# A change to a kernel

A Trainium2 kernel in Tile for eight cores. Each change is traced through the code before it is run; then its result is given, and at the end why.

## The inputs

From the reference program:

~~~python
D_MODEL = 1024
BATCH = 1
SEQ = 256
DEPTH = 2
GRID_W = 64
CTX_LEN = 256
M_HEADS = 4
M_DQK = 128
M_DV = 256
M_CHUNK = 64
M_QK = M_HEADS * M_DQK
M_V = M_HEADS * M_DV
M_GATES = 2 * 2 * M_HEADS
A_HEADS = 8
A_KV_HEADS = 2
A_GROUP = A_HEADS // A_KV_HEADS
A_HD = 128
A_Q = A_HEADS * A_HD
A_KV = A_KV_HEADS * A_HD
Q_BLOCK = 128
ROPE_THETA = 10000.0
C_WIDTH = D_MODEL
CONV_K = 3
D_FF = 4 * D_MODEL
N_MOD = 6
EPS = 1e-6
COL_SIZES = (M_QK, M_QK, M_V, M_V, M_GATES, A_Q, A_KV, A_KV, C_WIDTH, C_WIDTH, C_WIDTH, D_MODEL, D_MODEL, D_MODEL)
IN_COLS = sum(COL_SIZES)
kernel_name = 'hybrid_mlstm_gqa_shortconv_prefix_block'
_drawn_inputs = setup_float32
def setup_float32(seed: int = 0) -> dict:
    key = jax.random.key(0)
    ks = jax.random.split(key, 24)
    nrm = jax.random.normal
    f32 = jnp.float32
    ib = 0.1 * nrm(ks[8], (DEPTH, 2, 1, M_HEADS), f32)
    fb = 3.0 + jnp.linspace(0.0, 3.0, M_HEADS, dtype=f32)[None, None, None, :] + 0.1 * nrm(ks[9], (DEPTH, 2, 1, M_HEADS), f32)
    return {
        'x': nrm(ks[0], (BATCH, SEQ, D_MODEL), f32),
        'c': nrm(ks[1], (BATCH, D_MODEL), f32),
        'ctx': nrm(ks[2], (BATCH, CTX_LEN, D_MODEL), f32),
        'c_ctx': nrm(ks[3], (D_MODEL,), f32),
        'w_ada': nrm(ks[4], (DEPTH, D_MODEL, N_MOD * D_MODEL), f32) * (0.5 * D_MODEL ** -0.5),
        'b_ada': 0.02 * nrm(ks[5], (DEPTH, N_MOD * D_MODEL), f32),
        'norm1': 1.0 + 0.05 * nrm(ks[6], (DEPTH, D_MODEL), f32),
        'norm2': 1.0 + 0.05 * nrm(ks[7], (DEPTH, D_MODEL), f32),
        'w_in': nrm(ks[10], (DEPTH, D_MODEL, IN_COLS), f32) * D_MODEL ** -0.5,
        'mlstm_gate_b': jnp.concatenate([ib, fb], axis=2),
        'mlstm_norm': 1.0 + 0.05 * nrm(ks[11], (DEPTH, M_V), f32),
        'q_norm': 1.0 + 0.05 * nrm(ks[12], (DEPTH, A_HD), f32),
        'k_norm': 1.0 + 0.05 * nrm(ks[13], (DEPTH, A_HD), f32),
        'conv_w': nrm(ks[14], (DEPTH, CONV_K, C_WIDTH), f32) * CONV_K ** -0.5,
        'w_proj_m': nrm(ks[15], (DEPTH, M_V, D_MODEL), f32) * M_V ** -0.5,
        'w_proj_a': nrm(ks[16], (DEPTH, A_Q, D_MODEL), f32) * A_Q ** -0.5,
        'w_proj_c': nrm(ks[17], (DEPTH, C_WIDTH, D_MODEL), f32) * C_WIDTH ** -0.5,
        'w_out': nrm(ks[18], (DEPTH, D_MODEL, D_MODEL), f32) * D_MODEL ** -0.5,
        'w_up': nrm(ks[19], (DEPTH, D_MODEL, D_FF), f32) * D_MODEL ** -0.5,
        'w_down': nrm(ks[20], (DEPTH, D_FF, D_MODEL), f32) * D_FF ** -0.5,
        'final_norm': 1.0 + 0.05 * nrm(ks[21], (D_MODEL,), f32),
    }
def setup_float32(seed=0):
    import zlib
    import numpy as np
    out = dict(_drawn_inputs(seed))
    spreads = {}
    factors = {'mlstm_norm': 8.0, 'q_norm': 8.0, 'k_norm': 8.0}
    for name, (base, spread) in spreads.items():
        noise = np.random.default_rng([zlib.crc32(name.encode()), seed]).standard_normal(out[name].shape)
        drawn = base * np.exp(spread * noise) if base else spread * noise
        out[name] = __import__('jax').numpy.asarray(drawn.astype(out[name].dtype))
    for name, factor in factors.items():
        out[name] = (out[name] * factor).astype(out[name].dtype)
    return out
def setup_inputs():
    return {k: jnp.asarray(v).astype(jnp.bfloat16) for k, v in setup_float32(0).items()}
~~~

## The kernel

This version passes the check below. Parts that the changes do not touch are left out, as marked.

~~~python
import numpy as np
import concourse.bass as bass
from concourse import mybir
BF = mybir.dt.bfloat16
F32 = mybir.dt.float32
I32 = mybir.dt.int32
AF = mybir.ActivationFunctionType
OP = mybir.AluOpType
AX = mybir.AxisListType
EPS = 1e-6
COL = dict(mq=0, mk=512, mv=1024, mo=2048, mg=3072, aq=3088, ak=4112, av=4368,
           u=4624, gb=5648, gc=6672, ga=7696, gB=8720, gC=9744)
GROUPS = [list(range(8))]
# ... lines 14 to 39 left out
class K:
# ... lines 41 to 62 left out
    def sb(self, shape, dt, name, tag=None, bufs=None):
        kw = {}
        if bufs:
            kw["bufs"] = bufs
        return self.pool.tile(shape, dt, name=name, tag=tag or name, **kw)
# ... lines 68 to 72 left out
    def rsqrt(self, src, shape, scale, name):
        v = self.nc.vector
        x = self.sb(shape, F32, name + "x", tag="nwx", bufs=2)
        y = self.sb(shape, F32, name + "y", tag="nwy", bufs=2)
        t = self.sb(shape, F32, name + "t", tag="nwt", bufs=2)
        v.tensor_scalar(x[:], src, scale, EPS, op0=OP.mult, op1=OP.add)
        v.tensor_scalar(t[:].bitcast(I32), x[:].bitcast(I32), 1, None, op0=OP.logical_shift_right)
        v.tensor_scalar(y[:].bitcast(I32), t[:].bitcast(I32), -1.0, MAGIC, op0=OP.mult, op1=OP.add)
        for _ in range(2):
            v.scalar_tensor_tensor(t[:], y[:], -0.5, y[:], op0=OP.mult, op1=OP.mult)
            v.tensor_tensor(t[:], t[:], x[:], op=OP.mult)
            v.scalar_tensor_tensor(y[:], t[:], 1.5, y[:], op0=OP.add, op1=OP.mult)
        return y
# ... lines 86 to 99 left out
        with tc.tile_pool(name="sb", bufs=1) as self.pool, \
# ... lines 101 to 111 left out
    def load_win(self, l, names, gate=None):
        nc, ins, wp, pid = self.nc, self.ins, self.wp, self.pid
        w = ins["w_in"]
        W = self.W
        def src(c0, off, n):
            return w[l, :, bass.ds(off + c0, n)].rearrange("(k p) c -> p k c", p=128)
        for nm in names:
            n = dict(mg=16, mv=256, mo=256, at=384).get(nm, 128)
            W[nm] = wp.tile([128, 8, n], BF, name=f"w{nm}{l}", tag="w" + nm)
            if nm == "mg":
                self.ld(W[nm][:], w[l, :, 3072:3088].rearrange("(k p) c -> p k c", p=128), gate)
            elif nm == "at":
                kv = (pid // 4) * 128
                for j, (sn, off) in enumerate((("aq", pid * 128), ("ak", kv), ("av", kv))):
                    self.ld(W["at"][:, :, j * 128:(j + 1) * 128], src(COL[sn], off, 128), gate)
            elif nm[0] == "m":
                self.ld(W[nm][:], src(COL[nm], self.head * n, n), gate)
            else:
                self.ld(W[nm][:], src(COL[nm], pid * 128, 128), gate)
    def load_post(self, l, names, gate=None):
        nc, ins, wp, pid = self.nc, self.ins, self.wp, self.pid
        W = self.W
        for nm in names:
            if nm[0] == "p":
                W[nm] = wp.tile([128, 8, 128], BF, name=f"w{nm}{l}", tag="w" + nm)
                src = ins["w_proj_" + nm[1]][l, :, bass.ds(pid * 128, 128)].rearrange("(k p) c -> p k c", p=128)
            elif nm == "out":
                W[nm] = wp.tile([128, 1024], BF, name=f"wout{l}", tag="wout")
                src = ins["w_out"][l, bass.ds(pid * 128, 128), :]
            elif nm == "up":
                W[nm] = wp.tile([128, 8, 512], BF, name=f"wup{l}", tag="wup")
                src = ins["w_up"][l, :, bass.ds(pid * 512, 512)].rearrange("(k p) c -> p k c", p=128)
            else:
                W[nm] = wp.tile([128, 4, 1024], BF, name=f"wdown{l}", tag="wdown")
                src = ins["w_down"][l, bass.ds(pid * 512, 512), :].rearrange("(j p) c -> p j c", p=128)
            self.ld(W[nm][:], src, gate)
    def load_ada(self, l, c0, n, parts, gate=None):
        o = 0
        for t in parts:
            m = t.shape[2]
            self.ld(t, self.ins["w_ada"][l, :, bass.ds(self.pid * n + (c0 + o), m)].rearrange("(k p) c -> p k c", p=128), gate)
            o += m
    def mods(self, parts, bias, dst):
        n = sum(t.shape[2] for t in parts) // 128
        pm = self.psum()
        i = 0
        for t in parts:
            for u in range(t.shape[2] // 128):
                for k in range(8):
                    self.mm(pm[:, i * 2:i * 2 + 2], t[:, k, u * 128:(u + 1) * 128], self.sc[:, k, :], k == 0, k == 7, pm)
                i += 1
        m = self.sb([128, n, 2], F32, f"mods{n}")
        self.last = self.nc.vector.tensor_tensor(m[:], pm[:, 0:2 * n].rearrange("p (a b) -> p a b", b=2), bias.unsqueeze(2).to_broadcast([128, n, 2]), op=OP.add)
        self.bcast(dst, m[:], "R p a b -> S p R a b")
        return m
    def body(self):
        tc, nc, ins, pid = self.tc, self.nc, self.ins, self.pid
        sb, psum = self.sb, self.psum
        from concourse.masks import make_identity
        q, g = nc.sync, nc.gpsimd
        self.W = {}
        ENG = mybir.EngineType
        crow = sb([16, 128], BF, "crow")
        rows = sb([128, 128], BF, "rows")
        xin = [sb([128, 2, 1024], BF, f"xin{s}", tag=("P", "rSI")[s]) for s in range(2)]
        adaA = self.wp.tile([128, 8, 256], BF, name="adaA", tag="wmo")
        gbt = sb([128, 2], BF, "gbt")
# ... lines 179 to 185 stand in the diff
        self.modB1 = sb([128, 8, 6, 2], F32, "modB1")
        self.G = {}
        rope_np, mask_np = _tables()
        rope_d = nc.inline_tensor(rope_np, name="rope_tab")
        mask_d = nc.inline_tensor(mask_np, name="mask_tab")
        self.rope = sb([128, 2, 2, 128], F32, "rope")
        maskf = sb([128, 512], F32, "maskf", tag="og")
# ... lines 193 to 195 left out
        self.ordered = True
        with tc.manual_schedule(engines={ENG.PE, ENG.Activation, ENG.DVE, ENG.SP, ENG.Pool}):
            q.dma_start(out=crow[0:8, :], in_=ins["c"][0, :].rearrange("(k p) -> k p", p=128))
            q.dma_start(out=crow[8:16, :], in_=ins["c_ctx"][:].rearrange("(k p) -> k p", p=128))
            q.dma_start(out=xin[0][:], in_=ins["x"][0].rearrange("(j p) f -> p j f", p=128))
            q.dma_start(out=xin[1][:], in_=ins["ctx"][0].rearrange("(j p) f -> p j f", p=128))
            self.load_ada(0, 0, 256, [adaA[:]])
# ... lines 203 to 210 left out
            with tc.collective(replica_groups=GROUPS, shared_outs=[self.modA[:]], sems=1) as cc:
                self.cc, self.sem_i = cc, 0
# ... lines 213 to 218 left out
                for j, nm in enumerate(("q_norm", "k_norm")):
                    g.dma_start(out=qkg_b[:, :, j, :], in_=ins[nm][:, :].partition_broadcast(128))
# ... lines 221 to 223 left out
                nc.scalar.activation(sct[:], pt[:, 0:16], AF.Tanh, scale=0.5)
# ... lines 225 to 228 left out
                nc.vector.scalar_tensor_tensor(sc[:].rearrange("p k s -> p s k"), sct[:].rearrange("p (s k) -> p s k", s=2), 1.0,
                                               cc_[:].rearrange("p (s k) -> p s k", s=2), op0=OP.add, op1=OP.mult)
# ... lines 231 to 234 left out
                hs = sb([128, 4], F32, "hs4")
# ... lines 236 to 280 left out
        for d in range(2):
            g.tensor_copy(self.sel[:, d:d + 1], identf[:, 32 * d:32 * d + 1])
            g.tensor_tensor(self.selb[:, d:d + 1], identf[:, 32 * d:32 * d + 1], identf[:, 64 + 32 * d:65 + 32 * d], op=OP.add)
            g.tensor_scalar(self.nsel[:, d, :], self.selb[:, d:d + 1].to_broadcast([128, 128]), -1.0, None, op0=OP.mult)
# ... lines 285 to 288 left out
        self.ordered = False
        sc1 = self.modcol(0, 1)
        G = sb([128, 8, 2], F32, "G00")
        nc.vector.scalar_tensor_tensor(G[:], sc1, 1.0, colA[:, 8:16].unsqueeze(2).to_broadcast([128, 8, 2]), op0=OP.add, op1=OP.mult)
        sh = self.modcol(0, 0)
        B0 = {}
        for s in range(2):
            B0["xn1_%d" % s] = sb([128, 8, 256], BF, f"xn1_{s}_0", tag=f"X{s}")
        for k in range(8):
            nc.scalar.activation(B0["xn1_1"][:, k, :], px[k][:, 256:512], AF.Identity, bias=sh[:, k, 1:2], scale=G[:, k, 1:2])
            nc.vector.tensor_scalar(B0["xn1_0"][:, k, :], px[k][:, 0:256], G[:, k, 0:1], sh[:, k, 0:1], op0=OP.mult, op1=OP.add)
        self.gb = sb([128, 2], F32, "gb")
        self.ngb = sb([128, 2], F32, "ngb")
        g.tensor_copy(self.gb[:], gbt[:])
# ... lines 303 to 305 left out
        def late_setup():
            pt2 = psum(BF)
            self.tr(pt2[:, 0:128], rows[:], ident[:], pt2)
            self.cols = cols = sb([128, 128], F32, "cols")
            nc.vector.tensor_copy(cols[:, 18:28], pt2[:, 16:26])
            nc.vector.tensor_copy(cols[:, 36:44], pt2[:, 26:34])
            nc.vector.tensor_copy(cols[:, 44:74], pt2[:, 34:64])
            pxt = psum(BF)
            for k in range(8):
                self.tr(pxt[:, k * 64:(k + 1) * 64], xrow[:, k * 128:(k + 1) * 128], ident[0:64, 0:64], pxt)
            self.xres = [sb([128, 8, 32], F32, f"xres{s}") for s in range(2)]
            for s in range(2):
                nc.vector.tensor_copy(self.xres[s][:], pxt[:, 0:512].rearrange("p (k s t) -> p k s t", k=8, s=2)[:, :, s, :])
        self.late_setup = late_setup
        for nm in ("yc", "ya", "ym"):
            B0[nm] = sb([128, 8, 512], BF, f"{nm}0", tag=nm)
        adaB = self.wp.tile([128, 8, 512], BF, name="adaB", tag="wup")
# ... lines 323 to 377 stand in the diff
                xb = sb([128, 8, 16], BF, "fxb", bufs=2)
                nc.vector.tensor_tensor(xb[:], xn[:], self.cols[:, 60:68].unsqueeze(2).to_broadcast([128, 8, 16]), op=OP.mult)
                self.bcast_ap(fin[s][:].rearrange("p k (r t) -> p k r t", r=8), fin[s], xb[:], "R p k t -> S p k R t")
                pf = psum(BF)
                for k in range(8):
                    self.tr(pf[:, k * 128:(k + 1) * 128], fin[s][:, k, :], self.ident[:], pf)
                fs = sb([128, 1024], BF, "fs", bufs=2)
                nc.scalar.copy(fs[:, 0:512], pf[:, 0:512])
# ... lines 386 to 408 stand in the diff
    def bcast_ap(self, dst_ap, dst, src, pat, kind="repeat"):
        cc = self.cc
        s = cc.sems[self.sem_i]
        self.sem_i += 1
        inc = cc.remote_dma_broadcast_einops(dst_ap, src, remote_sem=s, **{kind: pat})
        cc.wait_inc(s, inc, acquire=[dst_ap])
    def modcol(self, l, j):
        if l == 0 and j < 2:
            t, o = self.modA, j * 8
        elif l == 0:
            t, o = self.modB0, (j - 2) * 8
        else:
            t, o = self.modB1, j * 8
        return t[:].rearrange("p r u s -> p (r u) s")[:, o:o + 8, :]
    def make_G(self, l, which):
        j = 0 if which == 0 else 3
        g0 = (28 if which == 0 else 44) + l * 8
        G = self.sb([128, 8, 2], F32, f"G{l}{which}")
        self.nc.vector.scalar_tensor_tensor(G[:], self.modcol(l, j + 1), 1.0, self.cols[:, g0:g0 + 8].unsqueeze(2).to_broadcast([128, 8, 2]),
                                            op0=OP.add, op1=OP.mult)
        self.G[l, which] = G
    def stat(self, x, t):
        nc = self.nc
        sq = self.sb([128, 8, 32], BF, "sq", bufs=2)
        nc.scalar.activation(sq[:, :, 0:t], x[:], AF.Square)
# ... lines 434 to 436 left out
        return self.rsqrt_act(ps[:, 0:t], [128, t], 1.0 / 1024, "st")
    def norm_ag(self, s, x, l, which, t, dst, ms=None):
        nc, sb = self.nc, self.sb
        ms = s if ms is None else ms
        bc = lambda ap: ap[:, :, ms:ms + 1].to_broadcast([128, 8, t])
        xg = sb([128, 8, 32], F32, "nxg", bufs=2)
        nc.gpsimd.tensor_tensor(xg[:, :, 0:t], x[:], bc(self.G[l, which][:]), op=OP.mult)
        r = self.stat(x, t)
        nc.vector.tensor_tensor(xg[:, :, 0:t], xg[:, :, 0:t], r[:].unsqueeze(1).to_broadcast([128, 8, t]), op=OP.mult)
        xb = sb([128, 8, t], BF, "nxb", tag=f"nxb{t}", bufs=2)
        self.last_xn = nc.vector.tensor_tensor(xb[:], xg[:, :, 0:t], bc(self.modcol(l, 0 if which == 0 else 3)), op=OP.add)
        self.bcast_ap(dst[:].rearrange("p k (r t) -> p k r t", r=8), dst, xb[:], "R p k t -> S p k R t")
    def gains(self, l):
        sb, g = self.sb, self.nc.gpsimd
# ... lines 451 to 461 left out
    def mixers(self, l, B, hooks):
        nc, tc, sb, psum, W, mm = self.nc, self.tc, self.sb, self.psum, self.W, self.mm
        full = l == 0
        ns = 2 if full else 1
        n = ns * 256
        xl, xc = B["xn1_0"], B["xn1_1"]
        seg = (xc, xl)
        v, a_, g = nc.vector, nc.scalar, nc.gpsimd
        v2 = lambda ap: ap.rearrange("p (s t) -> p s t", s=2)
        st = {}
        xo = sb([128, 8, 2, 128], BF, f"xo{l}", tag="xo")
        SI = sb([128, 2, 512], F32, f"rSI{l}", tag="rSI")
        SP, IT = SI[:, 0, :], SI[:, 1, :]
# ... lines 475 to 483 left out
        if not full:
            g.memset(ssq[:], 1.0)
        def own():
            self.last_xo = v.tensor_copy(xo[:, :, 0, :], xl[:, :, bass.ds(self.half * 128, 128)])
            if not full:
                hooks["own"]()
            if full:
                v.tensor_copy(xo[:, :, 1, :], xc[:, :, bass.ds(self.half * 128, 128)])
        def gates(i):
            if "wg" not in st:
                st["wg"] = 1
                wv = W["mg"][:].rearrange("p k (d t h) -> p k t d h", d=2, t=2)
                v.tensor_copy(wgx[:].rearrange("p k (t d m) -> p k t d m", t=2, d=2)[:, :, :, :, 0:1], wv[:, :, :, :, bass.ds(self.head, 1)])
            pg = psum()
            for k in range(8):
                mm(pg[:, 0:256], wgx[:, k, :], seg[i][:, k, :], k == 0, k == 7, pg)
            o = i * 256
            a_.activation(SP[0:1, o:o + 256], pg[64:65, 0:256], AF.Softplus, bias=self.ngb[64:65, l:l + 1], scale=-1.0)
            a_.activation(SP[32:33, o:o + 256], pg[96:97, 0:256][:, ::-1], AF.Softplus, bias=self.ngb[96:97, l:l + 1], scale=-1.0)
            v.tensor_scalar(IT[0:1, o:o + 256], pg[0:1, 0:256], self.gb[0:1, l:l + 1], None, op0=OP.add)
# ... lines 504 to 510 stand in the diff
            TA = self.TA
            a_.copy(TA[0:1, :], A[0:1, :])
            a_.copy(v2(TA[32:33, :]), v2(A[32:33, :])[:, :, ::-1])
            g.tensor_tensor(TA[64:65, :], A[0:1, :], TA[0:1, :], op=OP.subtract)
            g.tensor_tensor(v2(TA[96:97, :]), v2(A[32:33, :])[:, :, ::-1], v2(TA[32:33, :]), op=OP.subtract)
            v.tensor_tensor_scan(Q[:, 0, :], A[:], A[:], 0.0, op0=OP.max, op1=OP.max)
            v.tensor_tensor(Q[:, 1, :], NB[:], Q[:, 0, :], op=OP.subtract)
# ... lines 518 to 522 left out
            st.update(OWN=OWN)
# ... lines 524 to 527 left out
        def mk(i):
            pk = psum()
            for k in range(8):
                mm(pk[:, 0:256], W["mk"][:, k, :], seg[i][:, k, :], k == 0, k == 7, pk)
            a_.copy(kT[:, i * 256:(i + 1) * 256], pk[:, 0:256])
        def mq():
            pq = psum()
            for k in range(8):
                mm(pq[:, 0:128 * ns], W["mq"][:, k, :], xo[:, k, 0:ns, :], k == 0, k == 7, pq)
            a_.activation(qT[:, 0:ns, :], pq[:, 0:128 * ns].rearrange("p (s t) -> p s t", t=128), AF.Copy, scale=128.0 ** -0.5)
        def mv(i):
            pv = psum()
            for j in range(2):
                for k in range(8):
                    mm(pv[:, j * 256:(j + 1) * 256], seg[i][:, k, j * 128:(j + 1) * 128], W["mv"][:, k, :], k == 0, k == 7, pv)
            (a_.copy if i else v.tensor_copy)(VA[:, 2 * i:2 * i + 2, 0:256], pv[:].rearrange("p (j c) -> p j c", j=2))
# ... lines 544 to 546 left out
        def at(s):
            junk = sb([128, 128], F32, "junk")
            pa = []
            c0 = 0 if (full or s == 0) else 128
# ... lines 551 to 563 left out
            for j2 in range(2):
                for j in range(c0 // 128, 2):
                    src, r = pa[j2][:, j * 128:(j + 1) * 128], ra[:, 2 * j2 + j:2 * j2 + j + 1]
# ... lines 567 to 570 left out
            if s == 0:
                XA = sb([128, 2, 2, 128], F32, "XA")
                XB = sb([128, 2, 2, 128], F32, "XB")
                f = lambda ap: ap.rearrange("p a b (x h f) -> p (a b x) h f", x=2, h=2)
                g.tensor_tensor(f(XB[:])[:, :, 0, :], f(XN[:])[:, :, 1, :], f(self.GS[:])[:, :, 0, :], op=OP.mult)
                v.tensor_tensor(f(XB[:])[:, :, 1, :], f(XN[:])[:, :, 0, :], f(self.GS[:])[:, :, 1, :], op=OP.mult)
                v.tensor_tensor(XA[:], XN[:], self.GC[:], op=OP.mult)
                v.tensor_tensor(QK[:, 0:2], XA[:], XB[:], op=OP.add)
        def at_t():
            pt = psum(BF)
            for i in range(4):
                for j in range(2):
                    if j == 0 and not full and i >= 2:
                        continue
                    self.tr(pt[:, (j * 4 + i) * 128:(j * 4 + i + 1) * 128], QK[:, i, j, :], self.ident[:], pt)
            nq = 4 if full else 2
            v.tensor_copy(qkT[:, 0, 0:nq, :], pt[:, 0:128 * nq].rearrange("p (i t) -> p i t", t=128))
            a_.copy(qkT[:, 1], pt[:, 512:1024].rearrange("p (i t) -> p i t", t=128))
        def conv_mm():
            pgc, pu, pgb = psum(), psum(), psum()
            for nm, p in (("gc", pgc), ("u", pu), ("gb", pgb)):
                for i in range(ns):
                    for k in range(8):
                        mm(p[:, i * 256:(i + 1) * 256], W[nm][:, k, :], (xl, xc)[i][:, k, :], k == 0, k == 7, p)
            sv2 = lambda p: p[:, 0:n].rearrange("p (s t) -> p s t", t=256)
            gcs = sb([128, 2, 256], F32, "gcs")
            a_.copy(gcs[:, 0:ns, :], sv2(pgc))
            cu = self.keep([128, 2, 258], F32, "cu")
            if l == 0:
                g.memset(cu[:], 0.0)
            v.tensor_tensor(cu[:, 0:ns, 1:257], sv2(pu), gcs[:, 0:ns, :], op=OP.mult)
            cw = lambda kk: self.cols[:, 68 + 3 * l + kk:69 + 3 * l + kk]
            ct = sb([128, 2, 256], F32, "ctmp")
            a_.activation(ct[:, 0:ns, :], cu[:, 0:ns, 1:257], AF.Copy, scale=cw(1))
            v.scalar_tensor_tensor(ct[:, 0:ns, :], cu[:, 0:ns, 0:256], cw(0), ct[:, 0:ns, :], op0=OP.mult, op1=OP.add)
# ... lines 606 to 612 stand in the diff
            mx = sb([128, 4], F32, "mx")
            den = sb([128, 4], F32, "den")
            kTf = qkT[:, 1].rearrange("p i t -> p (i t)")
            for i in range(4 if full else 2):
                s0, nk = (0, 512) if i < 2 else (256, 256)
                if i == 3:
                    off = 256
# ... lines 620 to 624 left out
                v.tensor_reduce(mx[:, i:i + 1], pv_, axis=AX.X, op=OP.max)
                v.tensor_scalar(mx[:, i:i + 1], mx[:, i:i + 1], -sc, None, op0=OP.mult)
                a_.activation(P[:, i, 0:nk], pv_, AF.Exp, bias=mx[:, i:i + 1], scale=sc, accum_out=den[:, i:i + 1])
            v.reciprocal(den[:, 0:2 * ns], den[:, 0:2 * ns])
            for i in range(4 if full else 2):
                nk = 512 if i < 2 else 256
                v.tensor_scalar(P[:, i, 0:nk], P[:, i, 0:nk], den[:, i:i + 1], None, op0=OP.mult)
        PT = sb([128, 4, 256], BF, "PT")
        PTc = sb([128, 2, 256], BF, "PTc")
        def p_t():
            p = psum(BF)
            for i in range(2):
                for kt in range(4):
                    self.tr(p[:, kt * 256 + i * 128:kt * 256 + (i + 1) * 128], P[:, i, kt * 128:(kt + 1) * 128], self.ident[:], p)
            v.tensor_copy(PT[:].rearrange("p k q -> p (k q)"), p[:])
            if full:
                p = psum(BF)
                for i in range(2):
                    for kt in range(2):
                        self.tr(p[:, kt * 256 + i * 128:kt * 256 + (i + 1) * 128], P[:, 2 + i, kt * 128:(kt + 1) * 128], self.ident[:], p)
                a_.copy(PTc[:].rearrange("p k q -> p (k q)"), p[:, 0:512])
        def pv_mm():
# ... lines 647 to 649 left out
            if full:
                for kt in range(2):
                    mm(py[:, 256:512], vA[:, 2 + kt, :], PTc[:, kt, :], kt == 0, kt == 1, py)
            ya = sb([128, 512], BF, "ya_s")
            a_.copy(ya[:, 0:n], py[:, 0:n])
            self.bcast(B["ya"], ya[:, 0:n], "R p f -> S p R f")
        og = sb([128, 2, 256], F32, "og")
        def mo():
            po = psum()
            for i in range(ns):
                for k in range(8):
                    mm(po[:, i * 256:(i + 1) * 256], xo[:, k, i, :], W["mo"][:, k, :], k == 0, k == 7, po)
            a_.activation(og[:, 0:ns, :], po[:, 0:n].rearrange("p (s t) -> p s t", t=256), AF.Tanh, scale=0.5)
            g.tensor_scalar(og[:, 0:ns, :], og[:, 0:ns, :], 0.5, 0.5, op0=OP.mult, op1=OP.add)
            g.tensor_tensor(og[:, 0:ns, :], og[:, 0:ns, :], self.mgain[:, l:l + 1, :].to_broadcast([128, ns, 256]), op=OP.mult)
        flo = sb([128, 2, 2], F32, "flo")
        def columns():
            pc = psum()
# ... lines 668 to 672 left out
        def s_mm():
# ... lines 674 to 681 left out
            else:
                for i in range(4):
                    mm(pS[:, i * 128:(i + 1) * 128], kT[:, i * 128:(i + 1) * 128], qT[:, 0, :], True, True, pS)
                st["S"] = ((pS, 512),)
        E = [sb([128, 768], BF, f"E{d}") for d in range(2)]
        def weights(d):
# ... lines 688 to 690 left out
            def blk(p, c0, w, i):
                mm(p[:, c0:c0 + w], TA[:, i * 128:(i + 1) * 128], self.selb[:, d:d + 1].to_broadcast([128, w]), False, False, p)
            if full:
# ... lines 694 to 700 left out
                mm(pR2[:, 0:256], on, TM[:, 1:2, :].to_broadcast([128, 2, 128]), True, False, pR2)
# ... lines 702 to 704 left out
                R = (pR, pR2)
            else:
                mm(pR[:], on, TM[:, 1:2, :].to_broadcast([128, 4, 128]), True, False, pR)
# ... lines 708 to 710 left out
                R = (pR,)
            c = 0
            for (S, w), p in zip(st["S"], R):
                a_.activation(E[d][:, c:c + w], p[:, 0:w], AF.Exp)
                v.tensor_tensor(E[d][:, c:c + w], S[:, 0:w], E[d][:, c:c + w], op=OP.mult)
                c += w
        dn = sb([128, 2, 2], F32, "dn")
        HM = sb([128, 2, 256], F32, "HM")
        hs = sb([128, 2], F32, "hs")
        YM = sb([128, 2, 256], BF, "YM")
        num = {}
        def num_mm(d, s):
            p = psum()
            if s == 0:
                bl = ((128, 0), (256, 1), (512, 2), (640, 3)) if full else ((0, 0), (128, 1), (256, 2), (384, 3))
            else:
                bl = ((0, 0), (384, 1))
# ... lines 728 to 746 stand in the diff
                for dv in range(2):
                    c0 = (dv * ns + s) * 128
                    self.tr(pt[:, c0:c0 + 128], YM[:, s, dv * 128:(dv + 1) * 128], self.ident[:], pt)
            yms = sb([128, 512], BF, "ym_s")
            self.last_ym = a_.copy(yms[:, 0:n], pt[:, 0:n])
            self.bcast(B["ym"], yms[:, 0:n], "R p f -> S p R f")
        self.th = sb([128, 3, 512], F32, "th")
        def branch(b):
            nm = ("gC", "gB", "ga")[b]
            p = psum()
            for i in range(ns):
                for k in range(8):
                    mm(p[:, i * 256:(i + 1) * 256], W[nm][:, k, :], (xl, xc)[i][:, k, :], k == 0, k == 7, p)
            a_.activation(self.th[:, b, 0:n], p[:, 0:n], AF.Tanh, scale=0.5)
        hook = lambda nm: hooks.get(nm, lambda: None)()
        if full:
            gates(0), gates(1)
            own()
            chain()
            self.gains(0)
            mk(0), mk(1), mq()
            mv(0), mv(1)
            at(0)
# ... lines 770 to 784 stand in the diff
            hook("ym")
# ... lines 786 to 813 stand in the diff
        T = 256 if full else 128
        t = T // 8
        def cols(ap, s):
            if full:
                return ap[:, s * 256:(s + 1) * 256]
            return ap.rearrange("p (r q t) -> p r q t", r=8, q=2)[:, :, s, :]
        def ymk(s, h, dv):
            if full:
                y = B["ym"][:].rearrange("p r (v s t) -> p r v s t", v=2, s=2)
                return y[:, 2 * h:2 * h + 2, dv, s, :]
            y = B["ym"][:].rearrange("p r (v a q t) -> p r v a q t", v=2, a=4, q=2)
            return y[:, 2 * h:2 * h + 2, dv, :, s, :]
        newx = {}
        xin = {}
        xres = self.xres
        ms = (lambda s: s) if full else (lambda s: 0)
        def stage1(s):
            acc = []
            for b, nm in enumerate(("yc", "ya", "ym")):
                p = psum()
                for k in range(8):
                    rhs = ymk(s, k // 2, k % 2) if nm == "ym" else cols(B[nm][:, k, :], s)
                    o = p[:, 0:T] if full or nm == "ym" else p[:, 0:T]
                    mm(o, W["p" + nm[1]][:, k, :], rhs, k == 0, k == 7, p)
                m = sb([128, 256], F32, f"mg{b}", bufs=2)
                th = cols(self.th[:, b, :] if full else self.th[:, b, 0:256], s)
                mv = m[:, 0:T] if full else m[:, 0:T].rearrange("p (r t) -> p r t", r=8)
                pv = p[:, 0:T] if full else p[:, 0:T].rearrange("p (r t) -> p r t", r=8)
                v.scalar_tensor_tensor(mv, th, 1.0, pv, op0=OP.add, op1=OP.mult)
                acc.append(m)
            g.tensor_tensor(acc[0][:, 0:T], acc[0][:, 0:T], acc[1][:, 0:T], op=OP.add)
            mb = sb([128, 256], BF, "mb", bufs=2)
            v.tensor_tensor(mb[:, 0:T], acc[0][:, 0:T], acc[2][:, 0:T], op=OP.add)
            self.partial(s, lambda ct: [(W["out"][:, ct * 128:(ct + 1) * 128], mb[:, 0:T])], B["ra%d" % s], T)
        def resid(s, r, x, j, half, nm):
            p = psum()
# ... lines 850 to 856 stand in the diff
            return xn
        def stage2(s):
# ... lines 859 to 866 stand in the diff
                    j = jj * 2 + j2
                    for k in range(8):
                        mm(p[:, j2 * T:(j2 + 1) * T], W["up"][:, k, j * 128:(j + 1) * 128], B["xn2_%d" % s][:, k, :], k == 0, k == 7, p)
                rl = sb([128, 512], F32, f"rl{jj}", tag=("XN", "QK")[jj])
# ... lines 871 to 889 stand in the diff
        for c2 in range(4):
            p = psum()
            for c in range(2):
                ct = c2 * 2 + c
                ops = f(ct)
                for i, (w, x) in enumerate(ops):
                    mm(p[:, c * T:(c + 1) * T], w, x, i == 0, i == len(ops) - 1, p)
            e = nc.scalar.copy if c2 % 2 else nc.vector.tensor_copy
            self.last_snd = e(snd[:, c2 * 2:c2 * 2 + 2, 0:T], p[:, 0:2 * T].rearrange("p (c t) -> p c t", c=2))
        src = snd[:, :, 0:T].rearrange("p c (r t) -> p c r t", r=8)
        self.bcast(dst, src, "R p c S t -> S p R c t", "rearrange")
~~~

## The check

Each version is built for the chip and then run in the instruction-level simulator with its race detector on. The run must end, and the outputs must be finite and agree with the reference within bounds. A version can fail by a data race, a semaphore race, a deadlock, NaN or inf, wrong values, a read of memory that it has not written, or a refusal by the build. The simulator fills memory that was never written with NaN and refuses most reads of bytes that still belong to an earlier tile. Tile gives a tile its slot at its first write; tiles of one tag take their slots in the order in which the code first writes them, while other ready work may be reordered; a deadlock over slots is found when the kernel is built. The race detector takes semaphore waits and drains, with what follows from them, as order. Queue order serves between TensorE's matmuls and transposes, except in the row-tile case below; on another engine it does not order a compute instruction's write after an earlier compute instruction's read, whatever the distance. It also counts as data races, when nothing orders them, two engines on one PSUM bank and 32-partition quadrant, reads included; two matmuls from different row tiles of one tiling mode into one bank and quadrant; and two Pool instructions in which different Q7 cores both read or both write the same 16 partitions, the cores being counted from each operand's start partition. A wait on an engine's compute instruction covers its earlier compute instructions. Most reads of SBUF or PSUM bytes last written under another tensor's name are refused, padding included.

## Change 1, to the kernel above

~~~diff
--- before.py
+++ after.py
@@ -179,7 +179,7 @@
         self.ident = ident = sb([128, 128], BF, "ident")
         identf = sb([128, 128], F32, "identf")
         self.ones = sb([128, 128], BF, "ones")
-        self.onef = sb([128, 512], F32, "onef")
+        self.onef = sb([128, 1], F32, "onef")
         self.eps = sb([128, 1], F32, "eps")
         self.modA = sb([128, 8, 2, 2], F32, "modA")
         self.modB0 = sb([128, 8, 4, 2], F32, "modB0")
@@ -323,55 +323,79 @@
         self.load_ada(0, 2048, 512, [adaB[:]])
         with tc.collective(replica_groups=GROUPS, shared_outs=[B0[nm][:] for nm in ("yc", "ya", "ym")] + [self.modB0[:], self.modB1[:]], sems=5) as cc:
             self.cc, self.sem_i = cc, 0
-            def modb0():
-                self.mods([adaB[:]], self.cols[:, 18:22], self.modB0)
-                self.make_G(0, 1)
-                W0 = self.W
-                ada1 = [self.wp.tile([128, 8, c], BF, name=f"ada1{t}", tag=t) for t, c in (("wmv", 256), ("wat", 384), ("wmk", 128))]
-                parts = [t[:] for t in ada1]
-                self.load_ada(1, 0, 768, parts)
-                swap(lambda: self.load_win(1, ("u", "gc", "gb")))
-                self.load_post(0, ("up",))
-                self.mods(parts, self.cols[:, 22:28], self.modB1)
-                self.make_G(1, 0)
-                self.make_G(1, 1)
-                swap(lambda: self.load_win(1, ("mg",)))
-            self.load_post(0, ("pc", "pa", "out", "pm", "down"))
             W1 = {}
             def swap(f):
                 W0, self.W = self.W, W1
                 f()
                 self.W = W0
-            self.mixers(0, B0, {"late": late_setup, "mod": modb0,
-                                "ym": lambda: swap(lambda: self.load_win(1, ("mq", "mo"), self.last_ym))})
+            def modb0():
+                self.mods([adaB[:]], self.cols[:, 18:22], self.modB0)
+                self.make_G(0, 1)
+                self.load_post(0, ("up",))
+                self.mods(parts, self.cols[:, 22:28], self.modB1)
+                self.make_G(1, 0)
+                self.make_G(1, 1)
+            def late():
+                late_setup()
+                ada1 = [self.wp.tile([128, 8, c], BF, name=f"ada1{t}", tag=t) for t, c in (("wmv", 256), ("wat", 384), ("wmk", 128))]
+                parts.extend(t[:] for t in ada1)
+                self.load_ada(1, 0, 768, parts)
+                swap(lambda: self.load_win(1, ("u", "gc", "gb", "mg")))
+            parts = []
+            self.load_post(0, ("pc", "pa", "out", "pm", "down"))
+            for _ in self.mixers(0, B0, {"late": late, "mod": modb0,
+                                "ym": lambda: swap(lambda: self.load_win(1, ("mq", "mo"), self.last_ym))}):
+                pass
         B0.update(C0 := self.ybufs(0))
-        def hook0(i, s):
-            if i == 0:
-                swap(lambda: self.load_win(1, (("at",), ("mk", "mv"))[s], self.last_snd))
-            if i == 1:
-                swap(lambda: self.load_win(1, (("gC",), ("gB", "ga"))[s], self.last_xn))
-        with tc.collective(replica_groups=GROUPS, shared_outs=[t[:] for t in C0.values()], sems=6) as cc:
+        B1 = {"xn1_%d" % s: sb([128, 8, 256], BF, f"xn1_{s}_1") for s in range(2)}
+        PE = mybir.EngineType.PE
+        with tc.collective(replica_groups=GROUPS, shared_outs=[t[:] for t in C0.values()] + [t[:] for t in B1.values()], sems=8) as cc:
             self.cc, self.sem_i = cc, 0
             self.gains(1)
             self.act_table(AF.Sqrt, self.th[:, 2, 0:1])
-            self.post(0, B0, hook0)
-        self.W = W1
-        B1 = self.xbufs(1)
-        with tc.collective(replica_groups=GROUPS, shared_outs=[t[:] for t in B1.values()], sems=5) as cc:
+            s1, s2, up, down, fin = self.post(0, B0)
+            xn = [None, None]
+            with tc.manual_schedule(engines={PE}):
+                self.ordered = True
+                s1(0), s1(1)
+                s2(0)
+                s2(1)
+                swap(lambda: self.load_win(1, ("at", "mk", "mv"), self.last_xn))
+                up(0), down(0)
+                swap(lambda: self.load_win(1, ("gC", "gB", "ga"), self.last_snd))
+                up(1)
+                xn[0] = fin(0)
+                self.norm_ag(0, xn[0], 1, 0, 32, B1["xn1_0"])
+                down(1)
+                self.ordered = False
+            def ctx():
+                xn[1] = fin(1)
+                self.norm_ag(1, xn[1], 1, 0, 32, B1["xn1_1"])
+            self.W = W1
+            self.xres = xn
+            l1 = self.mixers(1, B1, {"ctx": ctx, "own": lambda: self.load_post(1, ("pc", "pa", "pm", "out", "up", "down"), self.last_xo)})
+            next(l1)
+        for nm in ("yc", "ya", "ym"):
+            B1[nm] = sb([128, 8, 256], BF, f"{nm}1", tag=nm)
+        with tc.collective(replica_groups=GROUPS, shared_outs=[B1[nm][:] for nm in ("yc", "ya", "ym")], sems=3) as cc:
             self.cc, self.sem_i = cc, 0
-            for s in range(2):
-                self.norm_ag(s, self.xres[s], 1, 0, 32, B1["xn1_%d" % s])
-            self.mixers(1, B1, {"own": lambda: self.load_post(1, ("pc", "pa", "pm", "out", "up", "down"), self.last_xo)})
+            next(l1, None)
         B1.update(C1 := self.ybufs(1))
         with tc.collective(replica_groups=GROUPS, shared_outs=[t[:] for t in C1.values()], sems=6) as cc:
             self.cc, self.sem_i = cc, 0
             self.act_table(AF.Sqrt, self.th[:, 2, 0:1])
-            self.post(1, B1)
+            s1, s2, up, down, fin = self.post(1, B1)
+            xf = [None, None]
+            for f in (s1, s2, up, down):
+                for s in range(2):
+                    f(s)
+            for s in range(2):
+                xf[s] = fin(s)
         fin = [sb([128, 8, 128], BF, f"fin{s}", tag=("yc", "ya")[s]) for s in range(2)]
         with tc.collective(replica_groups=GROUPS, shared_outs=[f[:] for f in fin], sems=2) as cc:
             self.cc, self.sem_i = cc, 0
             for s in range(2):
-                x = self.xres1[s]
+                x = xf[s]
                 r = self.stat(x, 16)
                 xn = sb([128, 8, 16], F32, "fxn", bufs=2)
                 nc.vector.tensor_tensor(xn[:], x[:], r[:].unsqueeze(1).to_broadcast([128, 8, 16]), op=OP.mult)
@@ -386,23 +410,14 @@
                 nc.vector.tensor_copy(fs[:, 512:1024], pf[:, 512:1024])
                 ov = self.outs[0][0, :, :].rearrange("(r q t) f -> q r t f", r=8, q=2, t=16)
                 nc.sync.dma_start(out=ov[s], in_=fs[:])
-    def xbufs(self, l):
-        sb = self.sb
-        n = 512 if l == 0 else 256
-        B = {}
-        for s in range(2):
-            B["xn1_%d" % s] = sb([128, 8, 256], BF, f"xn1_{s}_{l}", tag=f"X{s}")
-        for nm in ("yc", "ya", "ym"):
-            B[nm] = sb([128, 8, n], BF, f"{nm}{l}", tag=nm)
-        return B
     def ybufs(self, l):
         sb = self.sb
         T = 256 if l == 0 else 128
         B = {}
         for s in range(2):
             B["ra%d" % s] = sb([128, 8, 8, T // 8], BF, f"ra{s}_{l}", tag=f"X{s}")
-            B["xn2_%d" % s] = sb([128, 8, T], BF, f"xn2_{s}_{l}", tag=("P", "rQ")[s])
-            B["rb%d" % s] = sb([128, 8, 8, T // 8], BF, f"rb{s}_{l}", tag=("xo", "rSI")[s])
+            B["xn2_%d" % s] = sb([128, 8, T], BF, f"xn2_{s}_{l}", tag=("P", "rSI")[s])
+            B["rb%d" % s] = sb([128, 8, 8, T // 8], BF, f"rb{s}_{l}", tag=("xo", "rQ")[s])
         return B
     def bcast(self, dst, src, pat, kind="repeat"):
         return self.bcast_ap(dst[:], dst, src, pat, kind)
@@ -504,7 +519,7 @@
             v.tensor_scalar(IT[32:33, o:o + 256], pg[32:33, 0:256][:, ::-1], self.gb[32:33, l:l + 1], None, op0=OP.add)
         def chain():
             NB = sb([128, 512], F32, "rNB")
-            v.tensor_tensor_scan(NB[:], self.onef[:], SP[:], 0.0, op0=OP.mult, op1=OP.add)
+            v.tensor_tensor_scan(NB[:], self.onef[:].to_broadcast([128, 512]), SP[:], 0.0, op0=OP.mult, op1=OP.add)
             A = sb([128, 512], F32, "rA")
             v.tensor_tensor(A[:], IT[:], NB[:], op=OP.add)
             Q = sb([128, 2, 512], F32, f"rQ{l}", tag="rQ")
@@ -606,7 +621,9 @@
             v.scalar_tensor_tensor(ct[:, 0:ns, :], cu[:, 0:ns, 2:258], cw(2), ct[:, 0:ns, :], op0=OP.mult, op1=OP.add)
             yc = sb([128, 512], BF, "yc_s")
             v.tensor_tensor(yc[:, 0:n].rearrange("p (s t) -> p s t", t=256), ct[:, 0:ns, :], sv2(pgb), op=OP.mult)
-            self.bcast(B["yc"], yc[:, 0:n], "R p f -> S p R f")
+            st["yc"] = yc
+        def conv_out():
+            self.bcast(B["yc"], st["yc"][:, 0:n], "R p f -> S p R f")
         sc = 128.0 ** -0.5
         P = sb([128, 4, 512], BF, f"P{l}", tag="P")
         def scores():
@@ -728,19 +745,22 @@
             for b, (c0, i) in enumerate(bl):
                 mm(p[:, 0:257], E[d][:, c0:c0 + 128], VA[:, i, :], b == 0, b == len(bl) - 1, p)
             num[d, s] = p
-        def combine(s):
-            for d in range(2):
-                v.tensor_scalar(dn[:, s, d:d + 1], num[d, s][:, 256:257], 0.0, None, op0=OP.add)
-            dd = dn[:, s, :]
+        def combine():
+            for s in range(ns):
+                for d in range(2):
+                    v.tensor_copy(dn[:, s, d:d + 1], num[d, s][:, 256:257])
+            dd = dn[:, 0:ns, :]
             v.scalar_tensor_tensor(dd, dd, -1.0, dd, op0=OP.mult, op1=OP.max)
-            v.tensor_tensor(dd, dd, flo[:, :, s], op=OP.max)
+            v.tensor_tensor(dd, dd, flo[:, :, 0:ns].rearrange("p d s -> p s d"), op=OP.max)
             v.reciprocal(dd, dd)
-            a_.activation(HM[:, s, :], num[0, s][:, 0:256], AF.Copy, scale=dn[:, s, 0:1])
-            v.scalar_tensor_tensor(HM[:, s, :], num[1, s][:, 0:256], dn[:, s, 1:2], HM[:, s, :], op0=OP.mult, op1=OP.add)
-            hj = sb([128, 256], F32, "hj")
-            a_.activation(hj[:], HM[:, s, :], AF.Square, accum_out=hs[:, s:s + 1])
-            rh = self.rsqrt(hs[:, s:s + 1], [128, 1], 1.0 / 256, "rh")
-            v.scalar_tensor_tensor(YM[:, s, :], HM[:, s, :], rh[:], og[:, s, :], op0=OP.mult, op1=OP.mult)
+            for s in range(ns):
+                a_.activation(HM[:, s, :], num[0, s][:, 0:256], AF.Copy, scale=dn[:, s, 0:1])
+                v.scalar_tensor_tensor(HM[:, s, :], num[1, s][:, 0:256], dn[:, s, 1:2], HM[:, s, :], op0=OP.mult, op1=OP.add)
+                hj = sb([128, 256], F32, "hj")
+                a_.activation(hj[:], HM[:, s, :], AF.Square, accum_out=hs[:, s:s + 1])
+            rh = self.rsqrt(hs[:, 0:ns], [128, ns], 1.0 / 256, "rh")
+            for s in range(ns):
+                v.scalar_tensor_tensor(YM[:, s, :], HM[:, s, :], rh[:, s:s + 1], og[:, s, :], op0=OP.mult, op1=OP.mult)
         def ym_out():
             pt = psum(BF)
             for s in range(ns):
@@ -770,15 +790,13 @@
             columns(), s_mm(), weights(0), weights(1)
             at(1)
             hook("late")
-            conv_mm()
+            conv_mm(), conv_out()
             at_t()
             num_mm(0, 0), num_mm(1, 0)
-            mo()
-            combine(0)
             scores()
             num_mm(0, 1), num_mm(1, 1)
-            hook("mod")
-            combine(1)
+            mo()
+            combine()
             p_t()
             pv_mm()
             ym_out()
@@ -786,28 +804,36 @@
             branch(0)
             branch(1)
             branch(2)
+            hook("mod")
         else:
-            own()
-            conv_mm()
+            with tc.manual_schedule(engines={mybir.EngineType.PE}):
+                self.ordered = True
+                own()
+                conv_mm()
+                gates(1)
+                hooks["ctx"]()
+                self.ordered = False
+            yield
+            conv_out()
             at(0)
-            gates(1), mk(1), mv(1)
-            gates(0), mk(0), mq()
+            mk(1), mq()
+            gates(0), mk(0), mv(0)
             chain()
-            mv(0)
+            mv(1)
             at(1)
             columns(), s_mm(), weights(0), weights(1)
             at_t()
             mo()
             scores()
             num_mm(0, 0), num_mm(1, 0)
-            combine(0)
+            combine()
             p_t()
             pv_mm()
             ym_out()
             branch(0)
             branch(1)
             branch(2)
-    def post(self, l, B, hook=None):
+    def post(self, l, B):
         nc, sb, psum, W, mm = self.nc, self.sb, self.psum, self.W, self.mm
         v, a_, g = nc.vector, nc.scalar, nc.gpsimd
         full = l == 0
@@ -850,7 +876,7 @@
             for k in range(8):
                 mm(p[:, 0:T], self.ident[:], r[:, k].rearrange("p c t -> p (c t)"), k == 0, k == 7, p)
             gt = self.modcol(l, j)[:, :, ms(s):ms(s) + 1].to_broadcast([128, 8, t])
-            xn = sb([128, 8, t], F32, f"{nm}{s}_{l}")
+            xn = sb([128, 8, t], F32, f"{nm}{s}_{l}", tag=f"{nm}{s}" if nm == "xm" else f"xres{s}")
             pv = p[:, 0:T].rearrange("p (c t) -> p c t", c=8)
             v.scalar_tensor_tensor(xn[:], pv, half, gt, op0=OP.mult, op1=OP.mult)
             v.tensor_tensor(xn[:], xn[:], x, op=OP.add)
@@ -859,8 +885,9 @@
             x = xres[s][:] if full else xres[0][:].rearrange("p c (q t) -> p c q t", q=2)[:, :, s, :]
             newx[s] = resid(s, B["ra%d" % s], x, 2, 0.5, "xm")
             self.norm_ag(s, newx[s], l, 1, t, B["xn2_%d" % s], ms(s))
-        def stage3(s):
-            h = sb([128, 4, 256], BF, f"hh{s}", tag=("XA", "XB")[s])
+        hh = {}
+        def up(s):
+            h = hh[s] = sb([128, 4, 256], BF, f"hh{s}", tag=("XA", "XB")[s])
             for jj in range(2):
                 p = psum()
                 for j2 in range(2):
@@ -871,19 +898,11 @@
                 a_.activation(rl[:, 0:2 * T], p[:, 0:2 * T], AF.Relu)
                 v.tensor_tensor(h[:, jj * 2:jj * 2 + 2, 0:T], p[:, 0:2 * T].rearrange("p (j t) -> p j t", j=2),
                                 rl[:, 0:2 * T].rearrange("p (j t) -> p j t", j=2), op=OP.mult)
-            self.partial(s, lambda ct: [(W["down"][:, j, ct * 128:(ct + 1) * 128], h[:, j, 0:T]) for j in range(4)], B["rb%d" % s], T)
-        def stage4(s):
-            nx = resid(s, B["rb%d" % s], newx[s][:], 5, 1.0, "xf")
-            xin[s] = nx
-        for i, st in enumerate((stage1, stage2, stage3, stage4)):
-            for s in range(2):
-                st(s)
-                if hook:
-                    hook(i, s)
-        if full:
-            self.xres = [xin[0], xin[1]]
-        else:
-            self.xres1 = [xin[0], xin[1]]
+        def down(s):
+            self.partial(s, lambda ct: [(W["down"][:, j, ct * 128:(ct + 1) * 128], hh[s][:, j, 0:T]) for j in range(4)], B["rb%d" % s], T)
+        def fin(s):
+            return resid(s, B["rb%d" % s], newx[s][:], 5, 1.0, "xf")
+        return stage1, stage2, up, down, fin
     def partial(self, s, f, dst, T):
         nc, sb, psum, mm = self.nc, self.sb, self.psum, self.mm
         snd = sb([128, 8, 256], BF, "snd", bufs=2)
~~~

### Trace

1. Hunks in order.
 - `onef` shrinks from [128,512] to [128,1].
 - `body`: `late` now loads `ada1` into `wmv`, `wat`, `wmk`, plus layer 1 `u`, `gc`, `gb`, `mg`. `modb0` loses those loads. `mixers` becomes a generator. The `xn1` gathers of layer 1 move into the layer 0 post collective (sems=8), and a 3-sem collective follows. `xn1_*_1` get tags of their own. PE order is manual in parts.
 - `xbufs` goes. `ybufs` swaps: `xn2_1` takes `rSI`, `rb1` takes `rQ`.
 - The scan's first operand becomes a broadcast of `onef`.
 - `conv_mm` keeps `yc` in `st`; `conv_out` sends it.
 - `combine` handles all `s` at once, so four `num` banks are held.
 - The mixers order changes: `mod` comes last in layer 0, and layer 1 gains a `yield`.
 - `resid` tiles take tags `xm{s}` and `xres{s}`.
 - `stage3` splits into `up` and `down`; `fin` replaces `stage4`.

2. `onef`. The scan reads `self.onef[:].to_broadcast([128, 512])`, a step-0 free dimension over one written column. It stays fp32 in SBUF, starts at partition 0 like `SP`, and multiplies by the same ones. The fill of `onef` is in left-out lines, and so is the definition of `on` in `weights`. No printed line reads a wider `onef`. Closed on the printed lines.

3. Python binding. `ctx` uses `fin` and `xn` late-bound. It is called inside `next(l1)`, before `fin` is rebound to post(1)'s function and before `xn` is rebound in the last loop. `post(0)` captures `W = self.W` (W0) and `xres = self.xres` at its call, before `self.W = W1` and `self.xres = xn`. The body of `mixers(1)` first runs at `next(l1)`, so its `W` is W1. `parts` is filled in `late`, before `mod` reads it. Layer 0 contains no executed `yield`, and the `for` drains it. `self.th` is replaced only in that `next(l1)`, after `s1(0), s1(1)` have traced their reads.

4. Early loads in `late`. Does layer 1's `wu` overwrite layer 0's weights, which `conv_mm(), conv_out()` read after `hook("late")`? `load_win` creates a second tile with tag `wu`, and its DMA is traced before layer 0's reads. The pool depth is in a left-out line. With two slots there is nothing to wait for. With one, the new tile gets its slot only once the old tile is released, and a release depends on all accessors, the later ones included. `conv_mm` of layer 0 uses the captured W0 tiles and needs nothing from the new load: `cols` comes from `late_setup`, `xl` and `xc` from the start. SP is not in manual order here, so other ready work passes the waiting DMA. No cycle appears. `wmg` was last read by the `wgx` copy in `gates`; `wmv`, `wmk` and `wat` by `mv`, `mk` and `at(1)`, all earlier in code.

5. `mod` at the end. `adaB` (`wup`) is read by `mods` before `load_post(0, ("up",))` writes that tag. `ada1` is read by the second `mods`, and `swap(lambda: self.load_win(1, ("at", "mk", "mv"), self.last_xn))` comes later. `modB0` is first needed in `make_G(0, 1)` and post, both after its `wait_inc`. Collective 1 sends yc, ya, ym, modB0, modB1: indices 0 to 4 of 5.

6. Other semaphore counts. Collective 2: `s1` twice (0,1), `s2` twice (2,3), `down(0)` (4), `norm_ag(0)` (5), `down(1)` (6), `norm_ag(1)` (7): eight of eight. Collective 3: `conv_out`, `pv_mm`, `ym_out`: three of three. `self.cc` and `sem_i` are reset before `next(l1, None)`. Post(1) sends six. Each send has its own semaphore, in the same order on every core.

7. Manual PE order, collective 2. Sequence: s1(0), s1(1), s2(0), s2(1), up(0), down(0), up(1), fin(0), norm_ag(0), down(1), conv_mm, gates(1), fin(1), norm_ag(1).
 Is there a wait on something later? `up(0)` needs `xn2_0`, from s2(0). `fin(0)` needs `rb0`, sent by every core's `down(0)`. `conv_mm` needs only `xl`, from norm_ag(0). `gates(1)` uses `seg[1]`, and `seg = (xc, xl)`, so it is `xl`, not the context still to be gathered. `fin(1)` needs `rb1`, sent in `down(1)`. Every need points backwards. `snd` has two buffers for four uses, each released by its send.

8. Tag reuse inside collective 2, the riskiest place. Layer 1's `xo` takes the slot of `rb0`, whose last read is `fin(0)`, before `own()`. Layer 1's `SI` takes `rSI`, now `xn2_1`, last read in `up(1)`, before the prologue. With the old tags `SI` would have taken the slot of `rb1`, which `fin(1)` reads only after `gates(1)`; the swap removes that. `rQ` now holds `rb1`, and `Q` is first written in `chain`, after `ctx`.
 Could a remote write still arrive in a reused slot? All eight senders' data has been waited for by `cc.wait_inc(s, inc, acquire=[dst_ap])` before the last local read. Whether the collective holds its `shared_outs` to its end is not printed. Even then, PE needs neither `xo` nor `SI` for the matmuls up to `norm_ag(1)`.
 Sizes: `rb1` is 8*8*32*2 = 4096 bytes, and `Q` is 2*512*4 = 4096. They match.

9. `xres` tags. `fin(0)` of layer 0 writes a new tile in `xres0` after `s2(0)` read the old one, and its residual operand is `xm0`. Layer 1 reads `xres[0]` in both `stage2` calls, before its `fin` writes that tag. `xf1` is last read by `norm_ag(1)`. `xm0` of layer 1 follows `fin(0)` of layer 0. No read under an old name remains.

10. `combine`. `dn[:, 0:ns, :]` is indexed (s,d). `flo` is (d,s), and the `p d s -> p s d` view pairs dn[s,d] with flo[d,s], as before. For ns=1 only column 0 of `hs` and `dn` is written and read. `rsqrt` has shape [128,ns], and `rh[:, s:s + 1]` is a [P,1] scalar, legal for VectorE. The copy out of PSUM has one fp32 PSUM input and an SBUF output; the final combination reads only `num[1, s]` from PSUM. The Trainium skill's PSUM page allows one PSUM tensor input, and both forms keep that.

11. PSUM pressure. Four `num` tiles are held until `combine`. In between, `scores` tiles are freed by the Exp reads and the `mo` tile by Tanh, neither of which waits for `combine`. Four of eight banks are left for them. `combine` needs `num(0,1)` and `num(1,1)`, written before it, and `flo`. If all eight banks serve `psum()` (its definition is left out), no cycle follows.

12. `conv_out` and space. `st["yc"]` is written in `conv_mm` before `conv_out` in both layers. In layer 1 `B["yc"]` is added to the same dict object before the generator resumes, and its tag follows stage1's last read.
 Space: `xn1_*_1` add 8192 bytes. `onef` frees about 2044, and shared `xf`/`xm` tags free 2*1024 + 4*512 = 4096. Growth is about 2 KiB. The total cannot be formed.

13. Weighing. No certain fault was found. What stays open is the slot wait of layer 1's `wu`, the small growth in SBUF, and left-out uses of `onef`. The riskiest new access is layer 1's `SI` written into `rSI` inside the collective; `tag=("P", "rSI")[s]` together with `up(1)` before `next(l1)` closes it. The forecast is that the version passes, with a slot deadlock as the next most likely result.

Verdict before the run: it passes the check (chance of passing: 72 in 100).

### Result

The version passed the check.

## Why change 1 passed

A near version read memory that it had not written, or went out of bounds:

~~~text
concourse.bass_interp.WorkerFailure: Worker process crashed during simulation: 1 (exit code 1), 2 (exit code 1), 3 (exit code 1), 5 (exit code 1), 6 (exit code 1), 7 (exit code 1), 8 (exit code 1)
Worker 1 raised RuntimeError: Attempt to read data for sbuf tensor xn1_1_1_1074 (id: 149) accessed memory that's uninitialized
(The other workers' errors are in this exception's `raised`, and on stderr.)
~~~

From that version to this one:

~~~diff
--- before.py
+++ after.py
@@ -811,5 +811,5 @@
                 own()
                 conv_mm()
-                gates(0)
+                gates(1)
                 hooks["ctx"]()
                 self.ordered = False
@@ -817,8 +817,8 @@
             conv_out()
             at(0)
-            mk(0), mq()
-            gates(1), mk(1), mv(1)
+            mk(1), mq()
+            gates(0), mk(0), mv(0)
             chain()
-            mv(0)
+            mv(1)
             at(1)
             columns(), s_mm(), weights(0), weights(1)
~~~

The place that the near version broke is the layer 1 prologue, which runs in manual PE order inside the collective that still has to gather `xn1_1`. With `seg = (xc, xl)`, index 0 is `B["xn1_1"]`, the context half, and index 1 is `xl`, from `xn1_0`. `norm_ag(0, xn[0], 1, 0, 32, B["xn1_0"])` stands before `next(l1)`, so `xl` is announced before `conv_mm()` and `gates(1)` read it. `xc` is announced only by `ctx`, called after `gates(1)`.

The near version put `gates(0)` before `hooks["ctx"]()`. Its matmuls read `seg[0]`, `xn1_1`, before any traced broadcast or `acquire=[dst_ap]` covered it. The message names that tensor, `xn1_1_1_1074`, as uninitialized. `cc.wait_inc` by itself holds no engine here: this core's later reads and writes of the acquired buffer wait for the count, while a read written earlier does not wait for it. Layer 1's `xn1_1` now has its own tag, and at that point nothing has written it.

The later calls were swapped to match: `mk(1), mq()` and then `gates(0), mk(0), mv(0)` stand after `ctx`, so the first read of `xc` follows its gather. `chain()` still comes after both gates calls, and `IT` and `SP` are written at `o = i * 256` for either order.

On a chip. No chip run of this version is shown, and a pass in the simulator leaves that open.

The trace in hindsight. The forecast was right. Step 7 decided it: `gates(1)` uses `seg[1]`, which is `xl`, "not the context still to be gathered". The recounts hold: eight, three and six sends; 4096 bytes for `rb1` and `Q`; about 2 KiB of growth. Step 9's "No read under an old name remains" holds on the printed lines. Step 8 called tag reuse the riskiest place and step 13 singled out `rSI`, though the near version broke at the `xn1_1` read that step 7 closes. Steps 2, 4, 11 and 12 lean on left-out lines: the fill of `onef`, the depth of the weight pool, the definition of `psum()`, the SBUF total. The pass settles those doubts for the build and the simulator.

To carry over. When work is moved ahead of a gather announced with `wait_inc`, resolve each index to its buffer (here `seg = (xc, xl)`) and check that the announcement acquiring that buffer is written before the read.
